# A change to a kernel

A Trainium2 kernel in raw Bass for eight cores. Each change is traced through the code before it is run; then its result is given, and at the end why.

## The inputs

From the reference program:

~~~python
D_MODEL = 1024
BATCH = 8
SEQ = 2048
DEPTH = 1
HEAD_DIM = 64
N_Q_HEADS = 8
N_KV_HEADS = 2
GROUP = N_Q_HEADS // N_KV_HEADS
WINDOW = 128
BLOCK = 128
ATTN_WIDTH = N_Q_HEADS * HEAD_DIM
KV_WIDTH = N_KV_HEADS * HEAD_DIM
CONV_CHANNELS = 512
CONV_GROUPS = 8
CONV_WIDTH = 31
N_BRANCHES = 2
Q_OFF = 0
K_OFF = Q_OFF + ATTN_WIDTH
V_OFF = K_OFF + KV_WIDTH
GLU_OFF = V_OFF + KV_WIDTH
GATE_OFF = GLU_OFF + 2 * CONV_CHANNELS
IN_WIDTH = GATE_OFF + N_BRANCHES * D_MODEL
D_FF = int(math.ceil(8 * D_MODEL / 3 / 256)) * 256
EPS = 1e-5
NEG = -1e30
kernel_name = "hybrid_swa_sink_conformer_conv_gated"
def setup_inputs(seed: int = 0) -> dict:
    key = jax.random.key(seed)
    ks = jax.random.split(key, 20)
    L, D, C = DEPTH, D_MODEL, CONV_CHANNELS
    nrm = lambda k, shape, fan_in: jax.random.normal(k, shape, jnp.float32) * fan_in ** -0.5
    gain = lambda k, shape: 1.0 + 0.01 * jax.random.normal(k, shape, jnp.float32)
    small = lambda k, shape: 0.01 * jax.random.normal(k, shape, jnp.float32)
    return {
        "x": jax.random.normal(ks[0], (BATCH, SEQ, D), jnp.float32),
        "g_mix_norm": gain(ks[1], (L, D)),
        "w_in": nrm(ks[2], (L, D, IN_WIDTH), D),
        "b_in": small(ks[3], (L, IN_WIDTH)),
        "sinks": 0.5 * jax.random.normal(ks[4], (L, N_Q_HEADS), jnp.float32),
        "conv_w": nrm(ks[5], (L, CONV_WIDTH, C), CONV_WIDTH),
        "conv_b": small(ks[6], (L, C)),
        "ln_g": gain(ks[7], (L, C)),
        "ln_b": small(ks[8], (L, C)),
        "w_attn_proj": nrm(ks[9], (L, ATTN_WIDTH, D), ATTN_WIDTH),
        "w_conv_proj": nrm(ks[10], (L, C, D), C),
        "b_conv_proj": small(ks[11], (L, D)),
        "w_out": nrm(ks[12], (L, D, D), D),
        "g_ffn_norm": gain(ks[13], (L, D)),
        "w_ffn_in": nrm(ks[14], (L, D, 2 * D_FF), D),
        "w_ffn_down": nrm(ks[15], (L, D_FF, D), D_FF),
        "g_final": gain(ks[16], (D,)),
    }
~~~

## The kernel

This version passes the check below. Parts that the changes do not touch are left out, as marked.

~~~python
from contextlib import ExitStack
import numpy as np
import concourse.bass as bass
import concourse.mybir as mybir
from concourse.bass_utils import run_bass_kernel_spmd
F32 = mybir.dt.float32
BF16 = mybir.dt.bfloat16
I32 = mybir.dt.int32
AF = mybir.ActivationFunctionType
ALU = mybir.AluOpType
NCORES = 8
D = 1024
T = 2048
NTT = 16
NTG = 4
HD = 64
NQH = 8
ATTN_W = 512
CC = 512
CW = 31
Q_OFF = 0
K_OFF = 512
V_OFF = 640
GLU_OFF = 768
GATE_OFF = 1792
IN_W = 3840
DFF = 2816
NFF = 22
EPS = 1e-5
SCALE = HD ** -0.5
FF_GROUPS = [5, 5, 6, 6]
NRING = 14
MORD = [(c, g) for c in range(3) for g in range(2)] + [(c, 2) for c in range(3)] + [(3, g) for g in range(3)] \
    + [(c, 3) for c in range(4)] + [(c, g) for c in range(4, 8) for g in range(4)]
FORD = [(f, g) for f in range(2) for g in range(3)] + [(f, 3) for f in range(2)] \
    + [(f, g) for f in range(2, NFF) for g in range(4)]
NORMS = {n: 8 + n for n in range(8)}
NMW = 24
NRW = NMW + 2 * NFF
class Arena:
    def __init__(self, t, nbytes):
        self.t = t
        self.nbytes = nbytes
        self.off = 0
    def region(self, nbytes):
        o = self.off
        self.off += (nbytes + 31) // 32 * 32
        assert self.off <= self.nbytes, self.off
        return o
    def f32(self, off, n):
        assert off % 4 == 0 and off + 4 * n <= self.nbytes, (off, n)
        return self.t[:, off // 4: off // 4 + n]
    def bf16(self, off, n):
        assert off % 4 == 0 and n % 2 == 0 and off + 2 * n <= self.nbytes, (off, n)
        return self.t[:, off // 4: off // 4 + n // 2].bitcast(BF16)
    def i32(self, off, n):
        return self.t[:, off // 4: off // 4 + n].bitcast(I32)
def build_program():
    nc = bass.Bass("TRN2", target_bir_lowering=False)
    stack = ExitStack()
    def din(name, shape):
        return nc.dram_tensor(name, list(shape), F32, kind="ExternalInput").ap()
# ... lines 63 to 79 left out
    out_d = nc.dram_tensor("out", [T, D], F32, kind="ExternalOutput").ap()
    z_d = nc.dram_tensor("z_scratch", [4, 128, 32 + T], BF16, kind="Internal").ap()
    ARENA_BYTES = 211968
    arena_t = stack.enter_context(nc.sbuf_tensor("arena", [128, ARENA_BYTES // 4], F32))
    A = Arena(arena_t, ARENA_BYTES)
    GBC = A.region(4096)
    IDENT = A.region(256)
    IDF = A.region(64 * 4)
    ONES = A.region(256)
    NROW = 50
    CST = A.region(64 * 4)
    BVBC = A.region(128 * 4)
    SINK = A.region(8 * 4)
    SSO = A.region(48 * 4)
    RSTDO = A.region(48 * 4)
    EPSB = A.region(32)
    EM = A.region(64)
    MH = A.region(32)
    WCOL = A.region(16 * 8 * 4)
    DEN = A.region(16 * 4)
    JUNK = A.region(32)
    HT = A.region(32768)
    AC = A.region(32768)
    WAB = A.region(28672)
    XR = A.region(16384)
    XN = A.region(8192)
    QKVZ = A.region(4096 + 4096 + 4160 + 4352)
    QT1 = A.region(4096)
    ZS = A.region(17408)
    WS = A.region(8192)
    PT = A.region(8192 + 3072)
    TN = A.region(4096)
    LNR = A.region(8192 + 4096 + 4096 + 4096 + 4096)
# ... lines 113 to 127 left out
    hT = A.bf16(HT, 8 * T).rearrange("p (c t) -> p c t", c=8)
    attnT = A.bf16(AC, 4 * T).rearrange("p (c t) -> p c t", c=4)
    convT = A.bf16(AC + 16384, 4 * T).rearrange("p (c t) -> p c t", c=4)
    wqkv = A.bf16(WAB, 8 * 768).rearrange("p (k m) -> p k m", k=8)
# ... lines 132 to 138 left out
    ZPAD = 32
    zT = A.bf16(QKVZ + 12352, 2 * 512).rearrange("p (c t) -> p c t", c=2)
    zpad = A.bf16(QKVZ + 12352 + 2048, 4 * 32).rearrange("p (c t) -> p c t", c=4)
    ZSW = 544
# ... lines 143 to 163 left out
    def mT(c):
        return (mTa if c < 4 else mTb)[:, c % 4, :]
# ... lines 166 to 168 left out
    x2 = [A.f32(o, 1024) for o in x2_off]
    xn_f = A.bf16(HT, 1024)
    lo_f = A.f32(HT + 4096, 512)
    actT = A.bf16(XR, 6 * T).rearrange("p (f t) -> p f t", f=6)
    wd_sb = [A.bf16(o, 6 * 1024).rearrange("p (f n) -> p f n", f=6) for o in (ZS, LNR)]
    sgt = A.f32(LNR + 12288, 2 * 512).rearrange("p (b t) -> p b t", b=2)
    ps_t = stack.enter_context(nc.psum_tensor("ps", [128, 8 * 512], F32))
    ps = [ps_t[:, 512 * i:512 * (i + 1)] for i in range(8)]
# ... lines 177 to 179 left out
    R_CB, R_LG, R_LB, R_BCP = 30, 34, 38, 42
    B_K, B_GA, B_GB, B_G0, B_G1 = 4, 6, 10, 14, 22
    def col(i):
        return cst[:, i:i + 1]
    def sem(name):
        return stack.enter_context(nc.semaphore(name))
# ... lines 186 to 197 left out
    p_gbc, p_cst, p_wc, p_hT = sem("p_gbc"), sem("p_cst"), sem("p_wc"), sem("p_hT")
    p_q, p_k, p_v, p_s, p_pv, p_aT = (sem("p_" + n) for n in ("q", "k", "v", "s", "pv", "aT"))
    p_gb, p_ga, p_c, p_lm, p_lq = (sem("p_" + n) for n in ("gb", "ga", "c", "lm", "lq"))
    p_g0, p_ya, p_g1, p_yc = (sem("p_" + n) for n in ("g0", "ya", "g1", "yc"))
    p_o, p_h2, p_fg, p_fu, p_fd = (sem("p_" + n) for n in ("o", "h2", "fg", "fu", "fd"))
    a_sq, a_rt, a_hT, a_sink, a_exp, a_aT = (sem("a_" + n) for n in ("sq", "rt", "hT", "sink", "exp", "aT"))
    a_tanh, a_cid, a_csq, a_ln, a_rs, a_th = (sem("a_" + n) for n in ("tanh", "cid", "csq", "ln", "rs", "th"))
    a_g0, a_g1, a_sq2, a_h2, a_si = (sem("a_" + n) for n in ("g0", "g1", "sq2", "h2", "si"))
    a_fsq, a_frt, a_fhi = (sem("a_" + n) for n in ("fsq", "frt", "fhi"))
    v_gbc, v_w32, v_em, v_cst, v_wc, v_ap, v_hT = (sem("v_" + n) for n in ("gbc", "w32", "em", "cst", "wc", "ap", "hT"))
    v_q, v_k, v_v, v_dn, v_pn, v_tn1, v_z = (sem("v_" + n) for n in ("q", "k", "v", "dn", "pn", "tn1", "z"))
    v_ybf, v_mn, v_stB, v_stA, v_aff, v_cv = (sem("v_" + n) for n in ("ybf", "mn", "stB", "stA", "aff", "cv"))
    v_e2, v_e3, v_m, v_o, v_ap2 = (sem("v_" + n) for n in ("e2", "e3", "m", "o", "ap2"))
    v_act, v_d, v_frc, v_flo = (sem("v_" + n) for n in ("act", "d", "frc", "flo"))
    g_c, g_w32z, g_vone, g_zpad, g_diag = (sem("g_" + n) for n in ("c", "w32z", "vone", "zpad", "diag"))
    g_rs, g_sel, g_ln, g_g1, g_rs2, g_fhi = (sem("g_" + n) for n in ("rs", "sel", "ln", "g1", "rs2", "fhi"))
    C_SS, C_EPS, C_MH, C_ONESF, C_IOTA, C_ID, C_IDF, C_ONES = range(1, 9)
    def si(n, w):
        return 0 if n == 0 else 2 * n - (1 if w == 1 else 0)
    midx = {u: i for i, u in enumerate(MORD)}
    fidx = {u: i for i, u in enumerate(FORD)}
    ring_at = []
    count = [0] * NRING
    for i in range(NRW):
        count[i % NRING] += 32 if i < NMW and i % 3 == 0 else 16
        ring_at.append(count[i % NRING])
    def f_first(gi):
        return sum(FF_GROUPS[:gi])
    bank_of = {}
    freed = [None] * 8
    turn = [0, 4, 4]
    block = stack.enter_context(nc.Block())
    @block.tensor
    def _(pe):
        def claim(b, sem_, value):
            if freed[b] is not None:
                pe.wait_ge(*freed[b])
            freed[b] = (sem_, value)
        def bank(name, sem_, value):
            b = turn[1] + turn[0] % turn[2]
            turn[0] += 1
            claim(b, sem_, value)
            bank_of[name] = b
            return ps[b]
        def h_wait(tg):
            pe.wait_ge(v_hT, 4 * tg + 4)
            pe.wait_ge(a_hT, 4 * tg + 4)
        def proj(out, lhs, tg):
            for k in range(8):
                ins = pe.matmul(out=out, lhsT=lhs(k), rhs=hT[:, k, tg * 512:(tg + 1) * 512], start=k == 0, stop=k == 7)
            return ins
        def q_mm(out, k, h, tg):
            for g in range(2):
                ins = pe.matmul(out=out[64 * g:64 * g + 64, :], lhsT=wqkv[:, k, 256 * g + 64 * h:256 * g + 64 * h + 64],
                                rhs=hT[:, k, tg * 512:(tg + 1) * 512], start=k == 0, stop=k == 7,
                                tile_position=(0, 64 * g))
            return ins
        def hT_tile(tt):
            pe.wait_ge(v_ap, tt + 1)
            for hh in range(2):
                if tt < 4:
                    claim(2 * tt + hh, v_hT if hh == 0 else a_hT, tt + 1)
                    bank_of["hT", tt, hh] = 2 * tt + hh
                else:
                    bank(("hT", tt, hh), v_hT if hh == 0 else a_hT, tt + 1)
                o = ps_bf[bank_of["hT", tt, hh]]
                for c in range(4):
                    ins = pe.transpose(out=o[:, c * 128:(c + 1) * 128],
                                       in_=xn[:, tt % 4, (4 * hh + c) * 128:(4 * hh + c + 1) * 128], identity=ident)
                ins.then_inc(p_hT, 1)
        def k_unit(tg):
            o = bank(("k", tg), v_k, tg + 1)
            proj(o, lambda k: wqkv[:, k, 512:640], tg).then_inc(p_k, 1)
        def v_unit(tg):
            o = bank(("v", tg), v_v, tg + 1)
            for j in range(4):
                tt = 4 * tg + j
                for k in range(8):
                    ins = pe.matmul(out=o[:, j * 128:(j + 1) * 128], lhsT=hT[:, k, tt * 128:(tt + 1) * 128],
                                    rhs=wqkv[:, k, 640:768], start=k == 0, stop=k == 7)
            ins.then_inc(p_v, 1)
        def q_unit(tg, h):
            o = bank(("q", tg, h), v_q, 4 * tg + h + 1)
            for k in range(8):
                ins = q_mm(o, k, h, tg)
            ins.then_inc(p_q, 1)
        def scores(n, w):
            tg, kb = n // 4, n - 1 + w
            i = si(n, w)
            if w == 1 and n % 4 == 0:
                pe.wait_ge(v_q, 4 * tg + 4)
                pe.wait_ge(v_k, tg + 1)
            claim(0, a_exp, i + 1)
            claim(1, a_exp, i + 1)
# ... lines 292 to 313 left out
        def aT_block(n):
            pe.wait_ge(v_pn, n + 1)
            bank(("aT", n), a_aT, n + 1)
            o = ps_bf[bank_of["aT", n]]
            for c in range(4):
                ins = pe.transpose(out=o[:, c * 128:(c + 1) * 128], in_=attn_tm[:, n % 3, c * 128:(c + 1) * 128],
                                   identity=ident)
            ins.then_inc(p_aT, 1)
        def glu_b(t, u):
            o = bank(("gb", t, u), a_tanh, 4 * t + u + 1)
            for k in range(8):
                if t == 0 and u == 0 and k % 2 == 0:
                    pe.wait_ge(d_glu[k // 2], 32)
                ins = pe.matmul(out=o, lhsT=wglu[:, k, 512 + 128 * u:640 + 128 * u], rhs=hT[:, k, t * 512:(t + 1) * 512],
                                start=k == 0, stop=k == 7)
            ins.then_inc(p_gb, 1)
        def glu_a(t, u):
            o = bank(("ga", t, u), v_z, 4 * t + u + 1)
            proj(o, lambda k: wglu[:, k, 128 * u:128 * u + 128], t).then_inc(p_ga, 1)
        def conv(t, c):
            pe.wait_ge(d_fill[c], 64 * (t + 1))
            pe.wait_ge(g_diag, 4 * c + 4)
            o = bank(("c", t, c), a_csq, 4 * t + c + 1)
            for m in range(8):
                for cg in range(4):
                    ins = pe.matmul(out=o[32 * cg:32 * (cg + 1), :], lhsT=wS[:, 4 * c + cg, m, :],
                                    rhs=zs[c][:, cg, 4 * m:4 * m + 512], start=m == 0, stop=m == 7,
                                    tile_position=(0, 32 * cg))
            ins.then_inc(p_c, 1)
        def ln_sums(t):
            pe.wait_ge(g_c, C_ONES)
            pe.wait_ge(v_ybf, 4 * t + 4)
            o = bank(("lm", t), v_mn, 2 * t + 1)
            for c in range(4):
                ins = pe.matmul(out=o, lhsT=ones_bf, rhs=ybf[:, c, :], start=c == 0, stop=c == 3)
            ins.then_inc(p_lm, 1)
            pe.wait_ge(a_csq, 4 * t + 4)
            o = bank(("lq", t), v_stB, t + 1)
            for c in range(4):
                ins = pe.matmul(out=o, lhsT=ones_bf, rhs=ysq[:, c, :], start=c == 0, stop=c == 3)
            ins.then_inc(p_lq, 1)
        pe.wait_ge(g_c, C_ONESF)
        pe.wait_ge(d_grow, 16)
        for hh in range(2):
            claim(hh, v_gbc, hh + 1)
            pe.matmul(out=ps[hh], lhsT=onesf, rhs=grow[:, 512 * hh:512 * (hh + 1)], start=True, stop=True).then_inc(p_gbc, 1)
        pe.wait_ge(g_c, C_ID)
        for tt in range(4):
            hT_tile(tt)
        pe.wait_ge(g_c, C_IDF)
        pe.wait_ge(d_brow, 16 * 7)
        claim(3, v_cst, 1)
        pe.transpose(out=ps[3][:, 0:NROW], in_=brow, identity=identf[0:NROW, 0:NROW]).then_inc(p_cst, 1)
        h_wait(0)
        for h in range(4):
            claim(h, v_q, 4)
            bank_of["q", 0, h] = h
        o_k = bank(("k", 0), v_k, 1)
        for k in range(8):
            pe.wait_ge(d_qkv[k], 16)
            for h in range(4):
                ins = q_mm(ps[h], k, h, 0)
                if k == 7:
                    ins.then_inc(p_q, 1)
            ins = pe.matmul(out=o_k, lhsT=wqkv[:, k, 512:640], rhs=hT[:, k, 0:512], start=k == 0, stop=k == 7)
        ins.then_inc(p_k, 1)
        v_unit(0)
        pe.wait_ge(v_w32, 1)
        claim(2, v_wc, 1)
        selv = ident[0:32, 0:32].rearrange("p (m q) -> p m q", q=4)
        for G in range(16):
            for jj in range(4):
                ins = pe.matmul(out=ps[2][32 * jj:32 * (jj + 1), 8 * G:8 * (G + 1)],
                                lhsT=w32b[:, 32 * G:32 * (G + 1)], rhs=selv[:, :, jj],
                                start=True, stop=True, tile_position=(0, 32 * jj))
        ins.then_inc(p_wc, 1)
        scores(0, 1)
        hT_tile(4)
        hT_tile(5)
        scores(1, 1)
        hT_tile(6)
        hT_tile(7)
        pv(0)
        scores(1, 0)
        h_wait(1)
        k_unit(1)
        q_unit(1, 0)
        aT_block(0)
# ... lines 402 to 483 left out
        def h2_tile(tt):
            pe.wait_ge(v_ap2, tt + 1)
            bank(("h2", tt), a_h2, tt + 1)
            o = ps_bf[bank_of["h2", tt]]
            for c in range(8):
                ins = pe.transpose(out=o[:, c * 128:(c + 1) * 128], in_=xn[:, tt % 4, c * 128:(c + 1) * 128],
                                   identity=ident)
            ins.then_inc(p_h2, 1)
        for tt in range(NTT):
            if tt % 4 == 0:
                pe.wait_ge(v_m, midx[7, tt // 4] + 1)
            for fh in range(2):
                if tt == 0:
                    pe.wait_ge(d_wo[fh], 16)
                o = bank(("o", tt, fh), v_o, 2 * tt + fh + 1)
                for k in range(8):
                    ins = pe.matmul(out=o, lhsT=mT(k)[:, tt * 128:(tt + 1) * 128],
                                    rhs=w_out_sb[:, k, fh * 512:(fh + 1) * 512], start=k == 0, stop=k == 7)
                ins.then_inc(p_o, 1)
            if tt >= 2:
                h2_tile(tt - 2)
        for gi, nf in enumerate(FF_GROUPS):
            f0 = f_first(gi)
            for j in range(4 * f0, 4 * (f0 + nf)):
                f, tg = FORD[j]
                ig, iu = NMW + 2 * f, NMW + 2 * f + 1
                rg, ru = ig % NRING, iu % NRING
                if j == 4:
                    h2_tile(14)
                    h2_tile(15)
                if f == 0:
                    pe.wait_ge(a_h2, 4 * tg + 4)
                if tg == 0:
                    pe.wait_ge(d_ring[rg], ring_at[ig])
                o = bank(("fg", j), a_si, j + 1)
                proj(o, lambda k: ring[rg][:, k, :], tg).then_inc(p_fg, 1)
                if tg == 0:
                    pe.wait_ge(d_ring[ru], ring_at[iu])
                o = bank(("fu", j), v_act, j + 1)
                proj(o, lambda k: ring[ru][:, k, :], tg).then_inc(p_fu, 1)
            pe.wait_ge(d_wd[gi % 2], 16 * (gi // 2 + 1))
            for tt in range(NTT):
                if tt % 4 == 0:
                    pe.wait_ge(v_act, fidx[f0 + nf - 1, tt // 4] + 1)
                for fh in range(2):
                    j = 32 * gi + 2 * tt + fh
                    o = bank(("d", j), v_d, j + 1)
                    for fi in range(nf):
                        ins = pe.matmul(out=o, lhsT=actT[:, fi, tt * 128:(tt + 1) * 128],
                                        rhs=wd_sb[gi % 2][:, fi, fh * 512:(fh + 1) * 512], start=fi == 0, stop=fi == nf - 1)
                    ins.then_inc(p_fd, 1)
    @block.scalar
    def _(act):
        def square(tt):
            j = tt % 4
            act.wait_ge(d_x[j], 16 * (tt // 4 + 1))
            if tt >= 4:
                act.wait_ge(p_hT, 2 * (tt - 4) + 2)
            act.activation(out=xn[:, j, :], in_=xst[:, j, :], func=AF.Square, scale=1.0 / 32.0,
                           accum_out=ss[:, tt:tt + 1]).then_inc(a_sq, 1)
        def square_root(tt):
            square(tt)
            act.wait_ge(a_sq, tt + 1)
            act.activation(out=rstd[:, tt:tt + 1], in_=ss[:, tt:tt + 1], func=AF.Ln, bias=epsb).then_inc(a_rt, 1)
            act.wait_ge(a_rt, 2 * tt + 1)
            act.activation(out=rstd[:, tt:tt + 1], in_=rstd[:, tt:tt + 1], func=AF.Exp, scale=-0.5).then_inc(a_rt, 1)
        def hT_copy(tt):
            act.wait_ge(p_hT, 2 * tt + 2)
            act.activation(out=hT[:, 4:8, tt * 128:(tt + 1) * 128],
                           in_=ps_bf[bank_of["hT", tt, 1]][:, 0:512].rearrange("p (c j) -> p c j", c=4),
                           func=AF.Copy).then_inc(a_hT, 1)
        def aT_copy(n):
            act.wait_ge(p_aT, n + 1)
            act.activation(out=attnT[:, :, n * 128:(n + 1) * 128],
                           in_=ps_bf[bank_of["aT", n]][:, 0:512].rearrange("p (c j) -> p c j", c=4),
                           func=AF.Copy).then_inc(a_aT, 1)
        def exp(n, w):
            i = si(n, w)
            act.wait_ge(p_s, i + 1)
            if n >= 2:
                act.wait_ge(p_pv, n - 1)
            act.activation(out=ptb[:, n % 2, w, :, :].rearrange("p g q -> p (g q)"), in_=ps_t[:, 0:1024], func=AF.Exp,
                           scale=SCALE).then_inc(a_exp, 1)
        def glu_tanh(t, u):
            i = 4 * t + u
            act.wait_ge(p_gb, i + 1)
            if i >= 2:
                act.wait_ge(v_z, i - 1)
            act.activation(out=tnh[:, u % 2, :], in_=ps[bank_of["gb", t, u]], func=AF.Tanh, scale=0.5,
                           bias=col(B_GB + u)).then_inc(a_tanh, 1)
        def conv_out(t, c):
            i = 4 * t + c
            act.wait_ge(p_c, i + 1)
            if t >= 2:
                act.wait_ge(v_cv, i - 7)
            if t == 1 and c == 0:
                act.wait_ge(p_hT, 32)
            act.activation(out=y32[t % 2][:, c, :], in_=ps[bank_of["c", t, c]], func=AF.Identity,
                           bias=col(R_CB + c)).then_inc(a_cid, 1)
            if t >= 1:
                act.wait_ge(p_lq, t)
            act.activation(out=ysq[:, c, :], in_=ps[bank_of["c", t, c]], func=AF.Square,
                           bias=col(R_CB + c)).then_inc(a_csq, 1)
        def ln_root(t):
            act.wait_ge(v_stB, t + 1)
            act.activation(out=stB, in_=stB, func=AF.Ln).then_inc(a_ln, 1)
            act.wait_ge(a_ln, t + 1)
            act.activation(out=stB, in_=stB, func=AF.Exp, scale=-0.5).then_inc(a_rs, 1)
        def ln_tanh(t, c):
            i = 4 * t + c
            act.wait_ge(v_aff, i + 1)
            if i >= 2:
                act.wait_ge(v_cv, i - 1)
            act.activation(out=th[:, c % 2, :], in_=y32[t % 2][:, c, :], func=AF.Tanh).then_inc(a_th, 1)
        act.dma_start(out=grow, in_=g_mix_d).then_inc(d_grow, 16)
        act.dma_start(out=w32[1:32, :], in_=conv_w_d).then_inc(d_cw, 16)
        act.wait_ge(g_c, C_EPS)
        act.activation(out=junk, in_=epsb, func=AF.Ln)
        for tt in range(4):
            square_root(tt)
        for tt in range(4):
            hT_copy(tt)
        act.wait_ge(d_sink, 16)
        act.activation(out=expsink, in_=expsink, func=AF.Exp).then_inc(a_sink, 1)
        act.wait_ge(v_cst, 3)
        square_root(4)
        square_root(5)
        for h in (2, 3):
            act.wait_ge(p_q, h + 1)
            act.activation(out=qT[0][:, h, :], in_=ps[bank_of["q", 0, h]], func=AF.Identity, bias=col(h)).then_inc(v_q, 1)
        square_root(6)
        exp(0, 1)
        hT_copy(4)
        square_root(7)
        hT_copy(5)
        exp(1, 1)
        hT_copy(6)
        hT_copy(7)
        exp(1, 0)
        aT_copy(0)
        exp(2, 1)
        exp(2, 0)
        aT_copy(1)
        exp(3, 1)
        for t in range(NTG):
            for u in range(4):
                n = 4 * t + u
                if t >= 1:
                    exp(n, 1)
                if n == 1 or n >= 5:
                    aT_copy(2 if n == 1 else n - 2)
                if t >= 1 and u == 3:
                    conv_out(t - 1, 1)
                if t >= 2 and u == 0:
                    conv_out(t - 2, 3)
                glu_tanh(t, u)
                if n == 0:
                    exp(3, 0)
                if t >= 1:
                    exp(n, 0)
                if t == 0:
                    square(NORMS[n])
                if n - 1 in NORMS:
                    hT_copy(NORMS[n - 1])
                if t == 1:
                    square(NORMS[n])
                if t >= 1:
                    if t >= 3 and u == 0:
                        ln_tanh(t - 3, 0)
                        ln_tanh(t - 3, 1)
                    if t >= 2 and u == 1:
                        ln_root(t - 2)
                    if u >= 2:
                        conv_out(t - 1, 2 * u - 4)
                    if t >= 3 and u >= 2:
                        ln_tanh(t - 3, u)
        def gates(i):
            c, tg = MORD[i]
            eb = i % 2
            act.wait_ge(p_g0, i + 1)
            if i == 1:
                act.wait_ge(p_pv, 16)
            if i >= 2:
                act.wait_ge(v_e2, i - 1)
            act.activation(out=etmp[:, eb, 0, :], in_=ps[bank_of["g0", i]], func=AF.Tanh, scale=0.5,
                           bias=col(B_G0 + c)).then_inc(a_g0, 1)
            act.wait_ge(p_g1, i + 1)
            if i >= 2:
                act.wait_ge(v_e3, i - 1)
            act.activation(out=etmp[:, eb, 1, :], in_=ps[bank_of["g1", i]], func=AF.Tanh, scale=0.5,
                           bias=col(B_G1 + c)).then_inc(a_g1, 1)
        aT_copy(14)
        conv_out(2, 3)
        for i in range(32):
            gates(i)
            if i == 0:
                for c in range(4):
                    ln_tanh(1, c)
            if i == 1:
                aT_copy(15)
                ln_root(2)
            if i in (2, 3):
                ln_tanh(2, 2 * i - 4)
                conv_out(3, 2 * i - 4)
                ln_tanh(2, 2 * i - 3)
                conv_out(3, 2 * i - 3)
            if i == 5:
                ln_root(3)
            if i in (7, 8):
                ln_tanh(3, 2 * i - 14)
                ln_tanh(3, 2 * i - 13)
        def h2_copy(tt):
            act.wait_ge(p_h2, tt + 1)
            act.activation(out=hT[:, :, tt * 128:(tt + 1) * 128],
                           in_=ps_bf[bank_of["h2", tt]].rearrange("p (c j) -> p c j", c=8),
                           func=AF.Copy).then_inc(a_h2, 1)
        for tt in range(NTT):
            act.wait_ge(v_o, 2 * tt + 2)
            if tt >= 4:
                act.wait_ge(p_h2, tt - 3)
            act.activation(out=xn[:, tt % 4, :], in_=x2[tt], func=AF.Square, scale=1.0 / 32.0,
                           accum_out=ss[:, 16 + tt:17 + tt]).then_inc(a_sq2, 1)
            if tt >= 2:
                h2_copy(tt - 2)
        for j in range(4 * NFF):
            act.wait_ge(p_fg, j + 1)
            if j >= 2:
                act.wait_ge(v_act, j - 1)
            if j == 0:
                act.wait_ge(p_o, 32)
            act.activation(out=sgt[:, j % 2, :], in_=ps[bank_of["fg", j]], func=AF.Silu).then_inc(a_si, 1)
            if j == 3:
                h2_copy(14)
                h2_copy(15)
        act.wait_ge(p_fu, 4 * NFF)
        for tt in range(NTT):
            c = 32 + tt
            act.wait_ge(v_d, 96 + 2 * tt + 2)
            if tt >= 1:
                act.wait_ge(a_fsq, tt)
            act.activation(out=xn_f, in_=x2[tt], func=AF.Square, scale=1.0 / 32.0,
                           accum_out=ss[:, c:c + 1]).then_inc(a_fsq, 1)
            act.wait_ge(a_fsq, tt + 1)
            act.activation(out=rstd[:, c:c + 1], in_=ss[:, c:c + 1], func=AF.Sqrt, bias=epsb).then_inc(a_frt, 1)
            if tt < 14:
                act.wait_ge(v_frc, tt + 1)
                act.activation(out=x2[tt][:, 512:1024], in_=x2[tt][:, 512:1024], func=AF.Copy,
                               scale=rstd[:, c:c + 1]).then_inc(a_fhi, 1)
        act.wait_ge(v_frc, 16)
        act.wait_ge(g_fhi, 15)
        act.activation(out=lo_f, in_=lo_f, func=AF.Copy, scale=rstd[:, 47:48]).then_inc(a_fhi, 1)
        act.wait_ge(a_fhi, 15)
        act.dma_start(out=ov[:, 15, 0:512], in_=lo_f).then_inc(d_out, 16)
    @block.vector
    def _(dve):
        def apply(tt):
            if tt < 8:
                dve.wait_ge(a_rt, 2 * tt + 2)
            else:
                dve.wait_ge(g_rs, 2 * tt - 14)
            dve.scalar_tensor_tensor(out=xn[:, tt % 4, :], in0=xst[:, tt % 4, :], scalar=rstd[:, tt:tt + 1], in1=gbc,
                                     op0=ALU.mult, op1=ALU.mult).then_inc(v_ap, 1)
        def hT_copy(tt):
            dve.wait_ge(p_hT, 2 * tt + 1)
            dve.tensor_copy(out=hT[:, 0:4, tt * 128:(tt + 1) * 128],
                            in_=ps_bf[bank_of["hT", tt, 0]][:, 0:512].rearrange("p (c j) -> p c j", c=4)).then_inc(v_hT, 1)
        def q_out(tg, h):
            dve.wait_ge(p_q, 4 * tg + h + 1)
            if tg >= 2 and h == 0:
                dve.wait_ge(p_s, si(4 * (tg - 2) + 3, 0) + 1)
            dve.tensor_scalar(out=qT[tg % 2][:, h, :], in0=ps[bank_of["q", tg, h]], scalar1=col(h), scalar2=None,
                              op0=ALU.add).then_inc(v_q, 1)
        def k_out(tg):
            dve.wait_ge(p_k, tg + 1)
            dve.tensor_scalar(out=kT[:, tg * 512:(tg + 1) * 512], in0=ps[bank_of["k", tg]], scalar1=col(B_K), scalar2=None,
                              op0=ALU.add).then_inc(v_k, 1)
        def v_out(tg):
            dve.wait_ge(p_v, tg + 1)
            dve.tensor_tensor(out=v_aug[:, 4 * tg:4 * tg + 4, :, 0:64],
                              in0=ps[bank_of["v", tg]].rearrange("p (n g d) -> p n g d", n=4, g=2),
                              in1=bv_bc.rearrange("p (g d) -> p g d", g=2).unsqueeze(1).broadcast_to([128, 4, 2, 64]),
                              op=ALU.add).then_inc(v_v, 1)
        def pv_out(n):
            b = n % 2
# ... lines 768 to 771 left out
            dve.tensor_tensor(out=dn, in0=pso[:, :, :, 64], in1=expsink.rearrange("p (g h) -> p g h", g=2),
                              op=ALU.add).then_inc(v_dn, 1)
            dve.wait_ge(v_dn, 2 * n + 1)
            dve.reciprocal(out=den[:, b, :], in_=den[:, b, :]).then_inc(v_dn, 1)
# ... lines 776 to 780 left out
        def glu_t1(t, u):
            dve.wait_ge(a_tanh, 4 * t + u + 1)
            dve.tensor_scalar(out=tnh[:, u % 2, :], in0=tnh[:, u % 2, :], scalar1=1.0, scalar2=None,
                              op0=ALU.add).then_inc(v_tn1, 1)
        def glu_z(t, u):
            i = 4 * t + u
            dve.wait_ge(p_ga, i + 1)
            dve.wait_ge(v_tn1, i + 1)
            if i >= 2:
                dve.wait_ge(d_zst, 16 * (i - 1))
            dve.scalar_tensor_tensor(out=zT[:, u % 2, :], in0=ps[bank_of["ga", t, u]], scalar=col(B_GA + u),
                                     in1=tnh[:, u % 2, :], op0=ALU.add, op1=ALU.mult).then_inc(v_z, 1)
        def ybf_out(t, c):
            dve.wait_ge(a_cid, 4 * t + c + 1)
            if t >= 1:
                dve.wait_ge(p_lm, t)
            dve.tensor_copy(out=ybf[:, c, :], in_=y32[t % 2][:, c, :]).then_inc(v_ybf, 1)
        def ln_var(t):
            dve.wait_ge(p_lm, t + 1)
            dve.tensor_copy(out=stM, in_=ps[bank_of["lm", t]]).then_inc(v_mn, 1)
            if t >= 1:
                dve.wait_ge(g_ln, 8 * t)
            dve.wait_ge(v_mn, 2 * t + 1)
            dve.tensor_tensor(out=stA, in0=stM, in1=stM, op=ALU.mult).then_inc(v_mn, 1)
            dve.wait_ge(p_lq, t + 1)
            dve.wait_ge(v_mn, 2 * t + 2)
            dve.scalar_tensor_tensor(out=stB, in0=ps[bank_of["lq", t]], scalar=EPS, in1=stA, op0=ALU.add,
                                     op1=ALU.subtract).then_inc(v_stB, 1)
        def ln_mean(t):
            dve.wait_ge(a_rs, t + 1)
            dve.tensor_tensor(out=stA, in0=stM, in1=stB, op=ALU.mult).then_inc(v_stA, 1)
        def ln_affine(t, c):
            dve.wait_ge(g_ln, 8 * t + 2 * c + 2)
            dve.tensor_scalar(out=y32[t % 2][:, c, :], in0=y32[t % 2][:, c, :], scalar1=col(R_LG + c), scalar2=col(R_LB + c),
                              op0=ALU.mult, op1=ALU.add).then_inc(v_aff, 1)
        def ln_silu(t, c):
            dve.wait_ge(a_th, 4 * t + c + 1)
            dve.scalar_tensor_tensor(out=convT[:, c, t * 512:(t + 1) * 512], in0=th[:, c % 2, :], scalar=1.0,
                                     in1=y32[t % 2][:, c, :], op0=ALU.add, op1=ALU.mult).then_inc(v_cv, 1)
        for hh in range(2):
            dve.wait_ge(p_gbc, hh + 1)
            dve.tensor_copy(out=gbc[:, 512 * hh:512 * (hh + 1)], in_=ps[hh]).then_inc(v_gbc, 1)
        dve.wait_ge(g_c, C_ID)
        dve.tensor_tensor(out=emask, in0=ident[:, 0:32], in1=ident[:, 32:64], op=ALU.add).then_inc(v_em, 1)
        dve.wait_ge(v_em, 1)
        dve.tensor_tensor(out=emask, in0=emask, in1=ident[:, 64:96], op=ALU.add).then_inc(v_em, 1)
        dve.wait_ge(v_em, 2)
        dve.tensor_tensor(out=emask, in0=emask, in1=ident[:, 96:128], op=ALU.add).then_inc(v_em, 1)
        dve.wait_ge(v_gbc, 2)
        apply(0)
# ... lines 831 to 872 left out
        for t in range(NTG):
            for u in range(4):
# ... lines 875 to 884 left out
                    pv_out(n - 1)
                glu_t1(t, u)
                if 1 <= t < 3 and u == 3:
                    q_out(t + 1, 3)
                if t >= 1 and u == 3:
                    ybf_out(t - 1, 0)
                    ybf_out(t - 1, 1)
                glu_z(t, u)
                if n - 1 in NORMS:
                    hT_copy(NORMS[n - 1])
                if t >= 1:
                    if t >= 2 and u == 0:
                        ln_var(t - 2)
                    if u == 1 and t < 3:
                        k_out(t + 1)
                        q_out(t + 1, 0)
                        q_out(t + 1, 1)
                    if t >= 2 and u == 1:
                        ln_mean(t - 2)
                    if u == 2 and t < 3:
                        v_out(t + 1)
                    if t >= 2 and u == 3:
                        ln_affine(t - 2, 0)
                        ln_affine(t - 2, 1)
                    if t >= 3 and u == 0:
                        ln_affine(t - 3, 2)
                        ln_affine(t - 3, 3)
                    if t >= 3 and u == 1:
                        ln_silu(t - 3, 0)
                        ln_silu(t - 3, 1)
                    if t >= 3 and u >= 2:
                        ln_silu(t - 3, u)
                if n in NORMS:
                    apply(NORMS[n])
        def merge_a(i):
            eb = i % 2
            dve.wait_ge(p_ya, i + 1)
            dve.wait_ge(a_g0, i + 1)
            if i == 1:
                dve.wait_ge(d_zst, 256)
            if i >= 2:
                dve.wait_ge(v_m, i - 1)
            dve.scalar_tensor_tensor(out=etmp[:, eb, 2, :], in0=etmp[:, eb, 0, :], scalar=1.0, in1=ps[bank_of["ya", i]],
                                     op0=ALU.add, op1=ALU.mult).then_inc(v_e2, 1)
        def merge_c(i):
            c, tg = MORD[i]
            eb = i % 2
            dve.wait_ge(p_yc, i + 1)
            dve.wait_ge(g_g1, i + 1)
            if i >= 2:
                dve.wait_ge(v_m, i - 1)
            dve.scalar_tensor_tensor(out=etmp[:, eb, 3, :], in0=ps[bank_of["yc", i]], scalar=col(R_BCP + c),
                                     in1=etmp[:, eb, 1, :], op0=ALU.add, op1=ALU.mult).then_inc(v_e3, 1)
            dve.wait_ge(v_e3, i + 1)
            if c == 4 and tg == 0:
                dve.wait_ge(v_cv, 16)
                dve.wait_ge(p_lq, 4)
            dve.tensor_tensor(out=mT(c)[:, tg * 512:(tg + 1) * 512], in0=etmp[:, eb, 2, :], in1=etmp[:, eb, 3, :],
                              op=ALU.add).then_inc(v_m, 1)
        ybf_out(2, 2)
        ybf_out(2, 3)
# ... lines 946 to 948 left out
        for i in range(32):
            merge_a(i)
            if i == 0:
                for c in range(4):
                    ln_silu(1, c)
                ln_var(2)
            if i == 1:
# ... lines 956 to 960 left out
            if i in (2, 3):
                ybf_out(3, 2 * i - 4)
                ybf_out(3, 2 * i - 3)
                ln_silu(2, 2 * i - 4)
                ln_silu(2, 2 * i - 3)
            if i == 4:
                ln_var(3)
# ... lines 968 to 972 left out
            if i in (8, 9):
                ln_silu(3, 2 * i - 16)
                ln_silu(3, 2 * i - 15)
        def apply2(tt):
            dve.wait_ge(g_rs2, 2 * tt + 2)
            if tt == 0:
                dve.wait_ge(d_gbc, 16)
            dve.scalar_tensor_tensor(out=xn[:, tt % 4, :], in0=x2[tt], scalar=rstd[:, 16 + tt:17 + tt], in1=gbc,
                                     op0=ALU.mult, op1=ALU.mult).then_inc(v_ap2, 1)
        for tt in range(NTT):
            dve.wait_ge(d_x2[tt], 16)
            for fh in range(2):
                xs_ = x2[tt][:, fh * 512:(fh + 1) * 512]
                dve.wait_ge(p_o, 2 * tt + fh + 1)
                dve.scalar_tensor_tensor(out=xs_, in0=ps[bank_of["o", tt, fh]], scalar=0.5, in1=xs_, op0=ALU.mult,
                                         op1=ALU.add).then_inc(v_o, 1)
            if tt >= 1:
                apply2(tt - 1)
        apply2(15)
        for gi, nf in enumerate(FF_GROUPS):
            f0 = f_first(gi)
            for j in range(4 * f0, 4 * (f0 + nf)):
                f, tg = FORD[j]
                dve.wait_ge(a_si, j + 1)
                dve.wait_ge(p_fu, j + 1)
                if gi == 0 and f == 4 and tg == 0:
                    dve.wait_ge(p_h2, 16)
                if gi >= 1 and f == f0 and tg == 0:
                    dve.wait_ge(p_fd, 32 * gi)
                dve.tensor_tensor(out=actT[:, f - f0, tg * 512:(tg + 1) * 512], in0=sgt[:, j % 2, :],
                                  in1=ps[bank_of["fu", j]], op=ALU.mult).then_inc(v_act, 1)
            for tt in range(NTT):
                for fh in range(2):
                    j = 32 * gi + 2 * tt + fh
                    xs_ = x2[tt][:, fh * 512:(fh + 1) * 512]
                    dve.wait_ge(p_fd, j + 1)
                    if gi == 0:
                        dve.wait_ge(v_ap2, tt + 1)
                    else:
                        dve.wait_ge(v_d, j - 31)
                    dve.tensor_tensor(out=xs_, in0=xs_, in1=ps[bank_of["d", j]], op=ALU.add).then_inc(v_d, 1)
                if gi == 3:
                    for f_tt in ([tt - 1] if 1 <= tt < 15 else [14, 15] if tt == 15 else []):
                        c = 32 + f_tt
                        dve.wait_ge(a_frt, f_tt + 1)
                        dve.reciprocal(out=rstd[:, c:c + 1], in_=rstd[:, c:c + 1]).then_inc(v_frc, 1)
                        dve.wait_ge(v_frc, f_tt + 1)
                        if f_tt == 0:
                            dve.wait_ge(d_gbc, 32)
                        for h in {14: (0, 1), 15: (1,)}.get(f_tt, (0,)):
                            part = x2[f_tt][:, 512 * h:512 * h + 512]
                            dve.scalar_tensor_tensor(out=part, in0=part, scalar=rstd[:, c:c + 1],
                                                     in1=gbc[:, 512 * h:512 * h + 512], op0=ALU.mult,
                                                     op1=ALU.mult).then_inc(v_flo, 1)
    @block.gpsimd
    def _(pool):
        def rms_root(tt):
            pool.wait_ge(a_sq, tt + 1)
            pool.tensor_scalar(out=rstd[:, tt:tt + 1], in0=ss[:, tt:tt + 1], scalar1=EPS, scalar2=None,
                               op0=ALU.add).then_inc(g_rs, 1)
            pool.wait_ge(g_rs, 2 * tt - 15)
            pool.tensor_tensor(out=rstd[:, tt:tt + 1], in0=rstd[:, tt:tt + 1], in1=mhalf[:, 0:1],
                               op=ALU.pow).then_inc(g_rs, 1)
        def select(n, w):
            i = si(n, w)
            pool.wait_ge(a_exp, i + 1)
            sl = ptb[:, n % 2, w, :, :].rearrange("p g (h q) -> p g h q", h=4)
            if w == 1:
                pool.affine_select(out=sl, in_=sl, pattern=[[0, 2], [0, 4], [1, 128]], base=0, channel_multiplier=-1,
                                   compare_op=ALU.is_ge, fill=0.0).then_inc(g_sel, 1)
            else:
                pool.affine_select(out=sl, in_=sl, pattern=[[0, 2], [0, 4], [-1, 128]], base=-1, channel_multiplier=1,
                                   compare_op=ALU.is_ge, fill=0.0).then_inc(g_sel, 1)
        def ln_norm(t, c):
            if c == 0:
                pool.wait_ge(v_stA, t + 1)
            pool.tensor_tensor(out=y32[t % 2][:, c, :], in0=y32[t % 2][:, c, :], in1=stB, op=ALU.mult).then_inc(g_ln, 1)
            pool.wait_ge(g_ln, 8 * t + 2 * c + 1)
            pool.tensor_tensor(out=y32[t % 2][:, c, :], in0=y32[t % 2][:, c, :], in1=stA, op=ALU.subtract).then_inc(g_ln, 1)
# ... lines 1052 to 1082 left out
        def qkv_load(k):
            pool.dma_start(out=wqkv[:, k, :], in_=w_in_d[128 * k:128 * (k + 1), 0:768]).then_inc(d_qkv[k], 16)
        pool.memset(ones_bf, 1.0 / CC).then_inc(g_c, 1)
        pool.memset(v_aug[:, :, :, 64:65], 1.0).then_inc(g_vone, 1)
# ... lines 1087 to 1127 left out
        for i in range(32):
            c, tg = MORD[i]
            pool.wait_ge(a_g1, i + 1)
            pool.tensor_scalar(out=etmp[:, i % 2, 1, :], in0=etmp[:, i % 2, 1, :], scalar1=1.0, scalar2=1.0,
                               op0=ALU.add, op1=ALU.mult).then_inc(g_g1, 1)
            if i == 4:
                pool.wait_ge(p_c, 16)
# ... lines 1135 to 1150 left out
        for tt in range(NTT):
            c = 16 + tt
            pool.wait_ge(a_sq2, tt + 1)
            pool.tensor_scalar(out=rstd[:, c:c + 1], in0=ss[:, c:c + 1], scalar1=EPS, scalar2=None,
                               op0=ALU.add).then_inc(g_rs2, 1)
            pool.wait_ge(g_rs2, 2 * tt + 1)
            pool.tensor_tensor(out=rstd[:, c:c + 1], in0=rstd[:, c:c + 1], in1=mhalf[:, 0:1],
                               op=ALU.pow).then_inc(g_rs2, 1)
        def wd_load(gi):
            f0, nf = f_first(gi), FF_GROUPS[gi]
            if gi < 2:
                pool.wait_ge(p_o, 32)
            else:
                pool.wait_ge(p_fd, 32 * (gi - 1))
            pool.dma_start(out=wd_sb[gi % 2][:, 0:nf, :],
                           in_=w_fd_d[f0 * 128:(f0 + nf) * 128, :].rearrange("(f p) n -> p f n", p=128)).then_inc(d_wd[gi % 2], 16)
        wd_load(0)
        for f in range(NFF):
# ... lines 1169 to 1173 left out
        for tt in range(14):
# ... lines 1175 to 1178 left out
            pool.tensor_tensor(out=hi, in0=hi, in1=gbc[:, 512:1024], op=ALU.mult).then_inc(g_fhi, 1)
        pool.wait_ge(v_d, 127)
        pool.tensor_tensor(out=lo_f, in0=x2[15][:, 0:512], in1=gbc[:, 0:512], op=ALU.mult).then_inc(g_fhi, 1)
    @block.sync
    def _(sp):
        def x_load(tt):
            j = tt % 4
            if tt >= 4:
                sp.wait_ge(v_ap, tt - 3)
            sp.dma_start(out=xst[:, j, :], in_=xv[:, tt, :]).then_inc(d_x[j], 16)
        for tt in range(4):
# ... lines 1190 to 1204 left out
        for tt in range(5, 8):
            x_load(tt)
        sp.wait_ge(d_glu[2], 32)
        for tt in range(8, 12):
# ... lines 1209 to 1230 left out
        for tt in range(5):
            sp.dma_start(out=x2[tt], in_=xv[:, tt, :]).then_inc(d_x2[tt], 16)
        sp.wait_ge(v_cv, 16)
        for tt in range(5, 7):
            sp.dma_start(out=x2[tt], in_=xv[:, tt, :]).then_inc(d_x2[tt], 16)
        sp.wait_ge(p_yc, 32)
        for tt in range(7, 15):
            sp.dma_start(out=x2[tt], in_=xv[:, tt, :]).then_inc(d_x2[tt], 16)
        sp.wait_ge(v_m, 32)
        sp.dma_start(out=x2[15], in_=xv[:, 15, :]).then_inc(d_x2[15], 16)
        sp.wait_ge(v_ap2, 16)
        sp.dma_start(out=gbc, in_=g_fin_d.broadcast_to([128, D])).then_inc(d_gbc, 16)
        for tt in range(14):
            sp.wait_ge(v_flo, tt + 1)
            sp.wait_ge(g_fhi, tt + 1)
            sp.dma_start(out=ov[:, tt, :], in_=x2[tt]).then_inc(d_out, 16)
        sp.wait_ge(v_flo, 16)
        sp.dma_start(out=ov[:, 14, :], in_=x2[14]).then_inc(d_out, 16)
        sp.wait_ge(v_flo, 17)
        sp.dma_start(out=ov[:, 15, 512:1024], in_=x2[15][:, 512:1024]).then_inc(d_out, 16)
        sp.wait_ge(d_out, 16 * 17)
    stack.close()
    return nc
_NC_CACHE = {}
def _get_nc():
    if "nc" not in _NC_CACHE:
        _NC_CACHE["nc"] = build_program()
    return _NC_CACHE["nc"]
# ... lines 1259 to 1285 left out
def kernel(**inputs):
    inputs = {k: np.asarray(v) for k, v in inputs.items()}
    nc = _get_nc()
    in_maps = make_in_maps(inputs)
    res = run_bass_kernel_spmd(nc, in_maps, core_ids=list(range(NCORES)))
    out = np.stack([np.asarray(r["out"]).reshape(T, D) for r in res.results], axis=0)
    return out.astype(np.float32)
~~~

## The check

Each version is built for the chip and then run in the instruction-level simulator with its race detector on. The run must end, and the outputs must be finite and agree with the reference within bounds. A version can fail by a data race, a semaphore race, a deadlock, NaN or inf, wrong values, a read of memory that it has not written, or a refusal by the build. The simulator fills memory that was never written with NaN and refuses most reads of bytes that still belong to an earlier tile.

## Change 1, to the kernel above

~~~diff
--- before.py
+++ after.py
@@ -223,6 +223,8 @@
         ring_at.append(count[i % NRING])
     def f_first(gi):
         return sum(FF_GROUPS[:gi])
+    def parts(j):
+        return ((0, 256), (256, 256)) if j == 127 else ((0, 512),)
     bank_of = {}
     freed = [None] * 8
     turn = [0, 4, 4]
@@ -368,15 +370,13 @@
         for h in range(4):
             claim(h, v_q, 4)
             bank_of["q", 0, h] = h
-        o_k = bank(("k", 0), v_k, 1)
         for k in range(8):
             pe.wait_ge(d_qkv[k], 16)
             for h in range(4):
                 ins = q_mm(ps[h], k, h, 0)
                 if k == 7:
                     ins.then_inc(p_q, 1)
-            ins = pe.matmul(out=o_k, lhsT=wqkv[:, k, 512:640], rhs=hT[:, k, 0:512], start=k == 0, stop=k == 7)
-        ins.then_inc(p_k, 1)
+        k_unit(0)
         v_unit(0)
         pe.wait_ge(v_w32, 1)
         claim(2, v_wc, 1)
@@ -528,10 +528,12 @@
                 for fh in range(2):
                     j = 32 * gi + 2 * tt + fh
                     o = bank(("d", j), v_d, j + 1)
-                    for fi in range(nf):
-                        ins = pe.matmul(out=o, lhsT=actT[:, fi, tt * 128:(tt + 1) * 128],
-                                        rhs=wd_sb[gi % 2][:, fi, fh * 512:(fh + 1) * 512], start=fi == 0, stop=fi == nf - 1)
-                    ins.then_inc(p_fd, 1)
+                    for lo, w in parts(j):
+                        for fi in range(nf):
+                            ins = pe.matmul(out=o[:, lo:lo + w], lhsT=actT[:, fi, tt * 128:(tt + 1) * 128],
+                                            rhs=wd_sb[gi % 2][:, fi, fh * 512 + lo:fh * 512 + lo + w],
+                                            start=fi == 0, stop=fi == nf - 1)
+                        ins.then_inc(p_fd, 1)
     @block.scalar
     def _(act):
         def square(tt):
@@ -613,8 +615,8 @@
             act.activation(out=qT[0][:, h, :], in_=ps[bank_of["q", 0, h]], func=AF.Identity, bias=col(h)).then_inc(v_q, 1)
         square_root(6)
         exp(0, 1)
+        square_root(7)
         hT_copy(4)
-        square_root(7)
         hT_copy(5)
         exp(1, 1)
         hT_copy(6)
@@ -653,10 +655,10 @@
                         ln_tanh(t - 3, 1)
                     if t >= 2 and u == 1:
                         ln_root(t - 2)
+                    if t >= 3 and u >= 2:
+                        ln_tanh(t - 3, u)
                     if u >= 2:
                         conv_out(t - 1, 2 * u - 4)
-                    if t >= 3 and u >= 2:
-                        ln_tanh(t - 3, u)
         def gates(i):
             c, tg = MORD[i]
             eb = i % 2
@@ -718,7 +720,7 @@
         act.wait_ge(p_fu, 4 * NFF)
         for tt in range(NTT):
             c = 32 + tt
-            act.wait_ge(v_d, 96 + 2 * tt + 2)
+            act.wait_ge(v_d, 96 + 2 * tt + 2 + (tt == 15))
             if tt >= 1:
                 act.wait_ge(a_fsq, tt)
             act.activation(out=xn_f, in_=x2[tt], func=AF.Square, scale=1.0 / 32.0,
@@ -903,6 +905,8 @@
                         ln_mean(t - 2)
                     if u == 2 and t < 3:
                         v_out(t + 1)
+                    if t >= 3 and u >= 2:
+                        ln_silu(t - 3, u)
                     if t >= 2 and u == 3:
                         ln_affine(t - 2, 0)
                         ln_affine(t - 2, 1)
@@ -912,8 +916,6 @@
                     if t >= 3 and u == 1:
                         ln_silu(t - 3, 0)
                         ln_silu(t - 3, 1)
-                    if t >= 3 and u >= 2:
-                        ln_silu(t - 3, u)
                 if n in NORMS:
                     apply(NORMS[n])
         def merge_a(i):
@@ -1004,13 +1006,15 @@
             for tt in range(NTT):
                 for fh in range(2):
                     j = 32 * gi + 2 * tt + fh
-                    xs_ = x2[tt][:, fh * 512:(fh + 1) * 512]
-                    dve.wait_ge(p_fd, j + 1)
                     if gi == 0:
                         dve.wait_ge(v_ap2, tt + 1)
                     else:
                         dve.wait_ge(v_d, j - 31)
-                    dve.tensor_tensor(out=xs_, in0=xs_, in1=ps[bank_of["d", j]], op=ALU.add).then_inc(v_d, 1)
+                    for part, (lo, w) in enumerate(parts(j)):
+                        xs_ = x2[tt][:, fh * 512 + lo:fh * 512 + lo + w]
+                        dve.wait_ge(p_fd, j + part + 1)
+                        dve.tensor_tensor(out=xs_, in0=xs_, in1=ps[bank_of["d", j]][:, lo:lo + w],
+                                          op=ALU.add).then_inc(v_d, 1)
                 if gi == 3:
                     for f_tt in ([tt - 1] if 1 <= tt < 15 else [14, 15] if tt == 15 else []):
                         c = 32 + f_tt
~~~

### Trace

1. The diff, hunk by hunk.
- `parts(j)`: two column pieces (0,256) and (256,256) for j = 127, otherwise one piece of 512.
- Tensor queue, opening: the interleaved K projection of token group 0 is removed, and `k_unit(0)` follows the q loop. Touches a PSUM bank, `p_k`, `v_k`.
- Tensor queue, down projection: matmuls run per piece, with `p_fd` incremented per piece.
- Scalar queue, opening: `square_root(7)` moves ahead of `hT_copy(4)`.
- Scalar queue, main loop: `ln_tanh(t - 3, u)` moves ahead of `conv_out(t - 1, 2 * u - 4)`.
- Scalar queue, final norm: the `v_d` wait grows by one at tt = 15.
- Vector queue, main loop: `ln_silu(t - 3, u)` moves ahead of `ln_affine(t - 2, 0/1)`.
- Vector queue, down projection: the add runs per piece, with `p_fd` and `v_d` per piece.

2. Opening K projection. Does the bank or the semaphore order change? `turn` is [0, 4, 4], and no `bank(...)` call comes before either placement, because tiles 0 to 3 use `claim` directly. So `("k", 0)` still gets bank 4 and `("v", 0)` bank 5. Bank 4 was last claimed for hT tile 2, half 0, freed at `v_hT` 3, and `h_wait(0)` already asks for `v_hT` 4. The weights: the loop has waited on `d_qkv[0]` to `d_qkv[7]` before `k_unit(0)` runs, so every `wqkv[:, k, 512:640]` is present. `proj` reads `hT[:, k, 0:512]`, the same columns as before. `p_k` still reaches 1, after the fourth `p_q` as before. The tensor queue has no wait on v_q between these, so a Vector reader in either order is served. The removed lines carried no other wait.

3. Scalar opening. Could `square_root(7)` block `hT_copy(4)` in a cycle? `square(7)` waits for `d_x[3]` at 32 and `p_hT` at 8. `p_hT` 8 comes from hT tile 3, long before `exp(0, 1)`, which precedes it and needs scores that follow `h_wait(0)`. The load of tile 7 waits on `v_ap` 4, which hT tile 3 also needed. On the sync queue `x_load(5)`, `(6)`, `(7)` are consecutive, and tiles 5 and 6 were already squared, so no unseen line stands between. `a_sq` and `a_rt` keep their order of tiles. `hT_tile(6)` needs `a_hT` 5 for bank 7, which arrives after `square_root(7)`, and that step needs nothing of tile 6. No cycle.

4. Scalar `ln_tanh` moved, t = 3 only. u = 2: i = 2, waits `v_aff` 3 and `v_cv` 1. `v_aff` 3 comes from `ln_affine(0, 2)` at Vector (3,0), and `v_cv` 1 from `ln_silu(0, 0)` at Vector (3,1). u = 3: i = 3, waits `v_aff` 4 and `v_cv` 2, from the same places. Does either depend on the `conv_out` now behind it? `conv_out(2, 0)` gives `a_cid` 9, first wanted by `ybf_out(2, 0)` at Vector (3,3); that follows (3,1). `conv_out(2, 2)` gives `a_cid` 11, wanted by `ybf_out(2, 2)` after the loop. Neither feeds the waits above. The overwrite of `y32[0][:, 2, :]` by `conv_out(2, 2)` waits `v_cv` 3, which follows `ln_silu(0, 2)`.

5. Vector `ln_silu` moved. At u = 2 there is no affine to pass. At u = 3 `ln_silu(0, 3)` waits `a_th` 4 before `ln_affine(1, 0)` and `(1, 1)`. `a_th` 4 needs no `v_aff` above 4. The first `ln_tanh(1, c)` runs inside the later gates loop. `th[:, 1, :]` is reused only behind `v_cv`. The order of `v_cv` increments is unchanged.

6. Counts for the last down projection. gi = 3, tt = 15, fh = 1 gives j = 127. `p_fd` ends at 129, and its other waiters ask for at most 32 * 3 = 96. `v_d` ends at 129. Scalar's tt = 15 wait is 96 + 30 + 2 + 1 = 129, so `Square` over `x2[15]` follows both pieces. GpSimd's `v_d` 127 means j = 0 to 126, which covers `x2[15][:, 0:512]`. `v_d, j - 31` is 96 for both pieces. The final multiply of the upper half follows `a_frt` 16, hence both adds. Shapes: 128 x 256 for output, moving operand and addend, with moving columns 512 + lo up to 1024. All agree.

7. Accumulation bits. Does `start` on the second piece spoil the first? It clears the bits of the whole bank, as the Trainium skill's PSUM page states, but leaves the data. The first piece's group is already stopped, with six matmuls issued. The values survive.

8. Who touches the bank, and when? `o = bank(("d", j), v_d, j + 1)` is called once, outside the pieces, so both pieces are in one 2 KiB bank, columns 0 to 255 and 256 to 511, all 128 partitions. Tensor issues six matmuls into columns 0 to 255, the sixth with `then_inc(p_fd, 1)`, making 128. It goes straight on to six matmuls into columns 256 to 511 with no wait between. Vector, part = 0: `dve.wait_ge(p_fd, j + part + 1)` is 128, then it reads `ps[bank_of["d", j]][:, lo:lo + w]`, columns 0 to 255.
What orders that read against the second six matmuls? Their completion is `p_fd` 129, which Vector asks for only before part 1. Tensor waits for no `v_d` after the claim. So neither side waits for the other.

9. Are disjoint columns enough? The PSUM page says a TensorE write and a VectorE read on the same bank and 32-partition quadrant collide even at disjoint columns, raise an error without arbitration, and mostly give the reader wrong data. Both accesses here cover all four quadrants. The window is real: six matmuls of 256 columns take roughly 0.6 µs at the warm clock, and Vector is released at their start. In the unchanged lines j = 126 sits in a different rotating bank, and a reused bank is claimed behind the `v_d` of its reader.

10. Weighing. The moved Scalar and Vector steps and the K projection close, as do the counts. The one open fault is the bank shared by Tensor's second piece and Vector's first read at j = 127. Nothing orders it, and it would be met at the end of the run. The values are likely right if only bytes are compared, so the forecast rests on the check treating a bank conflict as a race. The expected failure is a PSUM bank conflict there.

Verdict before the run: it fails with a data race (chance of passing: 20 in 100).

### Result

The version failed with a data race.

~~~text
PsumBankConflict: PSUM bank conflict (core 0): DVE READ(ps) and the earlier PE WRITE(ps) both use PSUM bank 3, partitions 0-31, and nothing orders them: the earlier instruction is PE instruction #5055 and engine DVE is only synchronized with PE instructions through #5049.
Prior Instruction I-6190 :  PE Matmult out=[dt.float32@ps_set+1792:[[4096, 128], [1, 256]]] in=[dt.bfloat16@arena_set+99552:[[105984, 128], [1, 256]], dt.bfloat16@arena_set+62656:[[105984, 128], [1, 128]]] start_tensor_calc=False stop_tensor_calc=True tile_size=(128, 128) tile_position=(0, 0)  update:S[p_fd]++1
Current Instruction I-8878 : DVE TensorTensor out=[dt.float32@arena_set+31904:[[52992, 128], [1, 256]]] in=[dt.float32@arena_set+31904:[[52992, 128], [1, 256]], dt.float32@ps_set+1536:[[4096, 128], [1, 256]]] op=AluOpType.add  update:S[v_d]++1
~~~

## Trying a fix

Steps 8 and 9 found it: PE #5055 is the last matmul of j = 127's second piece, at 1792 in bank 3. DVE, synchronized through #5049 by `p_fd` 128, reads from 1536. Each piece needs its own bank and claim; a wait would cancel the intended overlap.

~~~diff
--- before.py
+++ after.py
@@ -528,6 +528,6 @@
                 for fh in range(2):
                     j = 32 * gi + 2 * tt + fh
-                    o = bank(("d", j), v_d, j + 1)
-                    for lo, w in parts(j):
+                    for part, (lo, w) in enumerate(parts(j)):
+                        o = bank(("d", j, part), v_d, j + part + 1)
                         for fi in range(nf):
                             ins = pe.matmul(out=o[:, lo:lo + w], lhsT=actT[:, fi, tt * 128:(tt + 1) * 128],
@@ -1014,5 +1014,5 @@
                         xs_ = x2[tt][:, fh * 512 + lo:fh * 512 + lo + w]
                         dve.wait_ge(p_fd, j + part + 1)
-                        dve.tensor_tensor(out=xs_, in0=xs_, in1=ps[bank_of["d", j]][:, lo:lo + w],
+                        dve.tensor_tensor(out=xs_, in0=xs_, in1=ps[bank_of["d", j, part]][:, lo:lo + w],
                                           op=ALU.add).then_inc(v_d, 1)
                 if gi == 3:
~~~

The second piece now takes the next bank in the rotation and waits for the `v_d` of that bank's previous reader, an earlier add that needs nothing from j = 127. Both engines can then work at once in different banks. The totals of `p_fd` and `v_d` stay 129, and no later printed claim follows. The small risk is a left-out reader of the old bank name, or a fault behind this late one. Chance of passing: 94 in 100.

The patched version passed the check.

The run confirms that a bank and claim for each piece remove the conflict and that no second fault lay behind it; the patched version was not run on a chip. The patch cures the fault. Tensor may still write the second piece while Vector adds the first, and the change stays whole. It gives up one more bank for j = 127. That the second piece gets a bank other than bank 3 is likely, as the `turn` values are left out. If it does, the bank's previous reader was an earlier add, since 31 down-projection units of the same group precede j = 127 and there are only eight banks.

## Why change 1 failed

Before the change, j = 127 was one accumulation group, and Vector read its bank only after that group's last matmul.

The rule is the Trainium skill's on PSUM: a TensorE write and a VectorE read of one bank and quadrant collide even at disjoint columns, without arbitration. A chip is harmed when the two overlap: it raises an error and the reader mostly gets wrong data (not run).

The trace in hindsight. The forecast was right, and by the true cause; steps 8 and 9 hold. Recounted: `p_fd` and `v_d` both end at 129, and the `v_d` wait at tt = 15 is 129. Step 9's "different rotating bank" for j = 126 rests on `turn` values that are left out, and step 2's remark that a Vector reader "in either order is served" on left-out Vector lines. The result settles step 10's doubt whether the check counts a bank conflict as a race. As the patched version keeps the moved steps and passed, their closures in steps 2 to 5 also hold in the simulator, taken together.

To carry over. When a PSUM result is split into column pieces that are signalled separately, check whether the later pieces are still being written to the same bank and quadrant while another engine reads the first; disjoint columns do not keep them apart.
